# A change to a kernel

A Trainium2 kernel in raw Bass. Each change is traced through the code before it is run; then its result is given, and at the end why.

## The inputs

From the reference program:

~~~python
D_MODEL = 1024
BATCH = 1
SEQ = 256
DEPTH = 2
EPS = 1e-6
D_FF = -(-8 * D_MODEL // (3 * 256)) * 256
POOL_WINDOWS = (2, 4, 8, 16)
POOL_WIDTH = D_MODEL // 2
POOL_GROUP = POOL_WIDTH // len(POOL_WINDOWS)
HGRN_HEADS = 4
HGRN_DK = 128
HGRN_DV = (D_MODEL // 2) // HGRN_HEADS
HGRN_CHUNK = 64
HGRN_KW = HGRN_HEADS * HGRN_DK
HGRN_VW = HGRN_HEADS * HGRN_DV
HYB_IN = POOL_WIDTH + 2 * HGRN_KW + 2 * HGRN_VW
HYB_OUT = POOL_WIDTH + HGRN_VW
DIL_GROUPS = ((128, 1), (512, 4), (2048, 16))
ATT_HEADS_PER_GROUP = 8
ATT_HEAD_DIM = 64
ATT_GROUP_WIDTH = ATT_HEADS_PER_GROUP * ATT_HEAD_DIM
N_ATT_HEADS = len(DIL_GROUPS) * ATT_HEADS_PER_GROUP
ATT_QKV = 3 * len(DIL_GROUPS) * ATT_GROUP_WIDTH
ATT_OUT = ATT_GROUP_WIDTH
REL_BUCKETS = 32
REL_MAX_DIST = 2048
N_HYB = (DEPTH + 1) // 2
N_ATT = DEPTH // 2
D_MIX = D_MODEL
FOX_HEADS = 8
FOX_HEAD_DIM = 64
FOX_WIDTH = FOX_HEADS * FOX_HEAD_DIM
Q_BLOCK = 128
S5_WIDTH = D_MIX - FOX_WIDTH
S5_GROUP = 16
S5_STATE = 64
def setup_inputs(seed=0):
    out = dict(first_inputs(seed))
    for name, value in second_inputs(seed + 1).items():
        if name != "x":
            out[name + "_2"] = value
    return out
def setup_inputs(seed=0):
    import zlib
    import numpy as np
    out = dict(_drawn_inputs(seed))
    spreads = {}
    factors = {'s5_a_re_2': 64.0,
     's5_a_im_2': 33.464,
     's5_log_dt_2': 41.136,
     's5_b_re_2': 40.496,
     's5_b_im_2': 38.424,
     's5_c_re_2': 51.176,
     's5_c_im_2': 43.112,
     's5_b_glu_2': 52.529,
     'mlstm_conv_b_2': 27.375,
     'mlstm_i_bias_2': 36.987,
     'moe_b_group_2': 22.079,
     'moe_b_expert_2': 26.955}
    for name, (base, spread) in spreads.items():
        noise = np.random.default_rng([zlib.crc32(name.encode()), seed]).standard_normal(out[name].shape)
        drawn = base * np.exp(spread * noise) if base else spread * noise
        out[name] = jnp.asarray(drawn.astype(out[name].dtype))
    for name, factor in factors.items():
        out[name] = (out[name] * factor).astype(out[name].dtype)
    return out
~~~

## The kernel

This version passes the check below. Parts that the changes do not touch are left out, as marked.

~~~python
import math
from contextlib import ExitStack
import numpy as np
import concourse.bass as bass
from concourse import mybir
ALU = mybir.AluOpType
ACTF = mybir.ActivationFunctionType
F32 = mybir.dt.float32
F32R = mybir.dt.float32r
I32 = mybir.dt.int32
AX = mybir.AxisListType
P = 128
S = 256
# ... lines 14 to 22 left out
ARENA = 16128
# ... lines 24 to 29 left out
PARAM_COLS = [
    ("c", 8), ("npre", 32), ("adab", 96), ("pscale", 4), ("lbl", 4), ("onorm", 1),
# ... lines 32 to 35 left out
CONST_COLS = [("ident", 128), ("onesd", 128), ("causal", 128), ("hm", 896), ("hsel", 16), ("tt", 256),
# ... lines 37 to 39 left out
    out, at = {}, 0
# ... lines 41 to 46 left out
CO, CN = offsets(CONST_COLS)
AO, AN = offsets(AUX_COLS)
def weight_plan():
# ... lines 50 to 55 left out
        for at, count in ranges:
# ... lines 57 to 70 left out
    for l in range(2):
# ... lines 72 to 75 left out
        else:
# ... lines 77 to 80 left out
            def values(half):
                for g in range(3):
                    k("att_w_qkv", (0,), 3072 + g * 512 + half * 256)
            narrow(0)
            values(0)
            narrow(1)
            narrow(2)
            values(1)
            narrow(3)
            rows("att_w_out", 4)
        first["ffn", l] = len(out)
# ... lines 92 to 94 left out
    for l in range(2):
# ... lines 96 to 99 left out
        else:
            for kind, pair in MLS_ORDER:
                cols("odd_w_in_2", (1024 * "qkvo".index(kind) + pair * 256, 1))
            rows("odd_w_out_2", 8)
        first["moe", l] = len(out)
        for i in range(NJOB * 4 + 1):
            if i < NJOB * 4:
                for part in range(4):
                    out.append(("moe_w_gate_up", "m", (l, i // 4, i % 4), 0, part))
# ... lines 109 to 114 left out
PLAN, FIRST = weight_plan()
# ... lines 116 to 125 left out
    11: (("v", 3, 0), ("v", 3, 1)), 12: (("o", 2, 0),), 13: (("o", 2, 1),), 14: (("o", 3, 0),), 15: (("o", 3, 1),),
}
MLS_SILUS = {2: 1, 5: 2, 10: 3}
WIDE_FFN = (("ffn", 0),)
# ... lines 130 to 135 stand in the diff
    at = 1
    for p in range(2, 12):
        n, part = ADA_PARTS[p]
        if p == 5:
# ... lines 140 to 145 stand in the diff
            if 8 * p + k not in ADA_BEHIND_LEVELS:
                step.setdefault(pieces[k], []).append(8 * p + k)
# ... lines 148 to 155 stand in the diff
ADA_STEP, ADA_TOTAL, ADA_END = ada_plan()
ADA_FIRST = (0, 1, 12, 2, 3, 4, 13, 5, 6, 7, 14, 8, 9, 15, 10, 11)
ADA_BY_PE = (12, 13, 14, 15)
def ada_count(x):
    return x + 1 - sum(1 for y in ADA_BY_PE if y <= x)
def ada_places():
    piece = {x: n for n, xs in ADA_STEP.items() for x in xs}
    piece.update((x, 22) for x in ADA_BEHIND_LEVELS)
    place, count, before, load = [], [], [], {}
    times, last = {}, {}
    for x in range(96):
# ... lines 167 to 178 left out
        times[i] = times.get(i, 0) + 1
        place.append(i)
        count.append(times[i])
        before.append(last.get(i))
        if x >= 20:
            early = piece[x] - (9 if 24 <= x < 28 else 3 if 28 <= x < 32 else 8 if 32 <= x < 40 else 6)
            if 22 <= i < 28:
                early = max(early, FIRST["ffn", 0])
            load.setdefault(max(early, piece.get(before[x], 0)), []).append(x)
        last[i] = x
    return place, count, before, load
ADA_PLACE, ADA_COUNT, ADA_BEFORE, ADA_LOAD = ada_places()
def raw_plan():
    place, count, before = [], [], []
    last, times, near, far = {}, {}, 0, 0
    for n, (_, kind, _, _, _) in enumerate(PLAN):
# ... lines 195 to 201 left out
        times[x] = times.get(x, 0) + 1
        count.append(times[x])
        before.append(last.get(x))
        last[x] = n
# ... lines 206 to 210 left out
class Own:
    def __init__(self, e, sig):
        self.e, self.sig, self.last = e, sig, None
    def __call__(self, ins, sig=None):
# ... lines 215 to 217 left out
        self.last = (sig.sem, sig.n)
        return self.last
    def frees(self, ins, u):
        sem, n = u.free
        ins.then_inc(sem, 1)
        self.last = (sem, n)
        return self.last
    def wait(self, at=None):
        sem, n = at or self.last
# ... lines 227 to 229 left out
        self.b, self.fill, self.free, self.before, self.piece = b, fill, free, before, piece
class Ring:
    def __init__(self, base, fill, free):
        self.base, self.fill, self.free = base, fill, free
        size = len(fill)
        self.i, self.filled, self.freed, self.prior, self.uses = 0, [0] * size, [0] * size, [None] * size, {}
    def take(self, tag, piece, k=1, fill=None, free=None):
# ... lines 237 to 239 left out
        before = []
# ... lines 241 to 243 left out
        last = b + k - 1
        if fill is None:
            self.filled[last] += 1
            fill = (self.fill[last], self.filled[last])
        if free is None:
            self.freed[last] += 1
            free = (self.free[last], self.freed[last])
        u = Use(self.base + b, fill, free, before, piece)
# ... lines 252 to 254 left out
        self.uses[tag] = u
# ... lines 256 to 266 left out
        self.t, self.at, self.end = t, at, end
    def take(self, n):
        at = self.at
# ... lines 270 to 272 left out
def build(nc, a, out):
    ctx = ExitStack()
    with ctx:
# ... lines 276 to 285 left out
        PSA = ctx.enter_context(nc.psum_tensor("PSA", [P, 2048], F32))
        PSB = ctx.enter_context(nc.psum_tensor("PSB", [P, 2048], F32))
        XT = sb("XT", 2048)
        XHL = sb("XHL", 4096, F32R)
        GHF = plain("GHF", 2048)
        GH = sb("GH", 2048, F32R)
        GLF = plain("GLF", 2048)
        GL = sb("GL", 2048, F32R)
        ACC = sb("ACC", 1024)
        AD = sb("AD", 2048)
# ... lines 296 to 304 left out
        AR = sb("AR", ARENA)
        MC = sb("MC", 168)
        SM = sb("SM", 800)
        CT = sb("CT", CN)
# ... lines 309 to 319 left out
        s_sq, s_t2, s_xl, s_diag, s_mu = (sig(f"s_{n}_made") for n in ("sq", "t2", "xl", "diag", "mu"))
        s_xn, s_v, s_y, s_upd, s_fin = (sig(f"s_{n}_made") for n in ("xn", "v", "y", "upd", "fin"))
        s_gh, s_gl = sig("s_gh_made"), sig("s_gl_made")
        ring = Ring(0, [sig(f"s_bank{i}_filled").sem for i in range(4)], [sig(f"s_bank{i}_free").sem for i in range(4)])
# ... lines 324 to 330 stand in the diff
            return PR[0:p, at + a0:at + a0 + n]
        def cst(name, a0=0, n=None, p=P):
            at, w = CO[name]
            n = w - a0 if n is None else n
            return CT[0:p, at + a0:at + a0 + n]
        ident, onesd = cst("ident"), cst("onesd")
# ... lines 337 to 340 left out
        junk, diag = T2[:, :], v3(T2[:, 1792:2048], 2)
# ... lines 342 to 344 left out
        st_post, st_pre, st_ln = (MC[:, 96 + 24 * i:120 + 24 * i] for i in range(3))
        def bank(b, lo=0, hi=512, p=P, p0=0):
            t = PSA if b < 4 else PSB
            o = (b % 4) * 512
            return t[p0:p0 + p, o + lo:o + hi]
        def quarter(t, b):
            return t[:, 512 * b:512 * b + 512]
# ... lines 352 to 355 left out
        def row_of(i, k):
            return ident[0:k, i:i + 1].to_broadcast([k, P])
# ... lines 358 to 364 left out
        ends = sorted(list(FIRST.values())[1:] + [len(PLAN)])
# ... lines 366 to 370 left out
        GLB, at = {}, 0
        for name, n in (("hyb", 3), (("ffn", 0), NF), ("att", 2), (("ffn", 1), NF), ("fox", 4), (("moe", 0), NTURN),
# ... lines 373 to 378 left out
        r = Region(AR, 0, ARENA)
# ... lines 380 to 386 left out
        poolw = v3(T2[:, 0:512], 4)
        ada_at = [AD[:, 1024 * i:1024 * i + 1024] for i in range(2)]
        ada_at += [AR[:, x:x + 1024] for x in range(2048, 15360, 1024)] + [T1[:, 0:1024]]
        ada_at += [YH, AR[:, 13824:14848]]
# ... lines 391 to 397 stand in the diff
        r = Region(AR, 0, ARENA)
        btab = r.take(6144)
        aqf, akf = v3(r.take(3072), 12), v3(r.take(3072), 12)
        avt = v3(r.take(3072), 2)
        apts = [T2[:, 768:1536], r.take(768)]
        aSb = [T1[:, 0:768], T1[:, 768:1536], T2[:, 0:768]]
        aot = GHF[:, 1024:2048]
        r = Region(AR, 0, ARENA)
        YS, fqf, fuf = (v3(r.take(1024), 4) for _ in range(3))
        glu = [T2[:, 1024:1536], T2[:, 1536:2048], RS[:, 512:1024], ACC[:, 512:1024]]
        fkf, fvt = v3(r.take(1024), 4), v3(r.take(1024), 2)
        fcf, fcw = r.take(256)[0:8, :], r.take(256)[0:8, :]
        fot = AR[:, r.at + 256:r.at + 1280]
        fSb, fpts = [r.take(256) for _ in range(3)], [r.take(256) for _ in range(2)]
        fpr = v3(AR[:, r.at:r.at + 1024], 4)
# ... lines 413 to 417 left out
        r = Region(AR, 15312, ARENA)
        foxg, mlsg = v3(r.take(64), 8), r.take(128)
        blk, cblk = AR[:, 1024:2048], AR[:, 2048:3072]
        An_n = v3(AR[:, 3072:3584], 4)
# ... lines 422 to 425 left out
        sHr, Nn = v3(RS[:, 0:512], 4), v3(ACC[:, 0:512], 4)
# ... lines 427 to 430 left out
        fq_at, fk_at = (tuple(v3(x[:, 1024 * y:1024 * y + 1024], 4) for y in range(2)) for x in (GHF, GLF))
        r = Region(AR, 0, ARENA)
# ... lines 433 to 445 left out
        etmp = [AR[:, 15504 + 256 * x:15760 + 256 * x] for x in range(2)]
        ediag = v3(etmp[0], 2)
        r = Region(AR, r.at, 15376)
# ... lines 449 to 497 left out
        s_sil, s_acc, s_eout, s_xp = (sig(f"s_{n}_made") for n in ("sil", "acc", "eout", "xp"))
# ... lines 499 to 505 left out
        def _(e):
            taken = [0]
            def mm(o, l, r, start, stop, skip=False):
                return e.matmul(o, l, r, start=start, stop=stop, skip_group_check=skip)
# ... lines 510 to 513 left out
            def use(tag, k=1, of=ring, fill=None, free=None):
                u = of.take(tag, taken[0] - 1, k, fill, free)
                for sem, n in u.before:
                    e.wait_ge(sem, n)
                return u
            def busy(count, b=None):
                prior = ring.prior[ring.i]
                if prior and b is None:
# ... lines 522 to 539 stand in the diff
                    ada_total(ADA_TOTAL[n])
                taken[0] += 1
                e.wait_ge(s_lo.sem, n + 1)
                return n, hi_slot(n), lo_slot(n)
            def half_of_features(u, half, stage):
# ... lines 545 to 560 left out
            def wide_half(u, half, stage):
                n, h, l = piece()
                h, l = v3(h, 4), v3(l, 4)
                for f in range(2):
                    large_and_small = v3(bank(u.b + f), 2)
                    for k in range(4):
# ... lines 567 to 569 left out
                        mm(large_and_small, h[:, k, f * P:(f + 1) * P], xhl[:, :, kk, :], half == k == 0, kk == 7, skip=True)
                        t = mm(large_and_small[:, 1, :], l[:, k, f * P:(f + 1) * P], xh[:, kk, :], False, kk == 7, skip=True)
# ... lines 572 to 602 left out
            def down(i, made, first, last, bank_of=lambda b: 4 + b):
                n, h, l = piece()
                e.wait_ge(s_gl.sem, made)
                for b in range(4):
                    ts, fs = slice(b // 2 * P, b // 2 * P + P), slice(b % 2 * 512, b % 2 * 512 + 512)
                    t = mm3(bank(bank_of(b)), gh[:, i, ts], gl[:, i, ts], h[:, fs], l[:, fs], first, last)
                    if last:
                        t.then_inc(s_y.sem, 1)
                if not last:
                    t.then_inc(s_used.sem, 1)
            def down_by_tiles(rows, made, last, bank_of=lambda b: 4 + b, first=False, between=None):
                ps = []
                for m in range(2):
# ... lines 616 to 618 left out
                    for x, i in enumerate(rows):
                        end = last and x == len(rows) - 1
                        if m == 0:
                            ps.append(piece())
                            e.wait_ge(s_gl.sem, made[x])
                        n, h, l = ps[x]
# ... lines 625 to 632 left out
            def into_features(stage, src, by, ready, each=1):
                st = STAGE[stage]
                for j in range(8):
# ... lines 636 to 640 left out
                    for m in range(2):
                        to, part = bank(u.b, o + m * P, o + m * P + P), src[:, m * 1024 + j * P:m * 1024 + j * P + P]
                        t = e.transpose(to, part, ident) if by is None else mm(to, part, by[m], True, True)
                    if j % each == each - 1:
                        t.then_inc(u.fill[0], 1)
            def into_features_by_tiles(st, by, ready, between):
                us = [use(("tp", st, j), free=(s_t2.sem, 8 * st + j + 2)) for j in range(0, 8, 2)]
                for m in range(2):
                    e.wait_ge(*ready[m])
                    for j in range(8):
                        o, at = j % 2 * 256 + m * P, m * 1024 + j * P
                        to, part = bank(us[j // 2].b, o, o + P), XT[:, at:at + P]
                        t = e.transpose(to, part, ident) if by is None else mm(to, part, by[:, m, :], True, True)
                        if m and j % 2:
                            t.then_inc(us[j // 2].fill[0], 1)
                    if m == 0:
                        for _ in range(between):
                            mm(bank(4, 0, 256), ident, cst("hm", 0, 256), True, True)
            def pre(n):
# ... lines 660 to 666 stand in the diff
                    e.wait_ge(sem, n)
            def layer_norm(k):
                st = STAGE[STAGES[5 + k]]
                for m in range(2):
# ... lines 671 to 680 left out
                    if m == 0:
                        e.wait_ge(s_ta.sem, 8 * k + 4)
                        for _ in range(4):
                            mm(bank(5, 0, 256), ident, cst("hm", 0, 256), True, True)
            def layer_norm_and_logits(k):
                l = k // 2
                st = STAGE["moe", l]
                wr = v3(par("wr", l * 160, 160), 8)
                for m in range(2):
# ... lines 690 to 699 left out
                    if m == 0:
                        e.wait_ge(s_ta.sem, 8 * k + 1)
                        for _ in range(4):
                            mm(bank(5, 0, 256), ident, cst("hm", 0, 256), True, True)
# ... lines 704 to 710 left out
            def turn(i, src, n, made):
                u = use(("pt", i), 1 if n <= 4 else 2, of=pring)
                e.wait_ge(*made)
                for x in range(n):
                    t = e.transpose(bank(u.b + x // 4, (x % 4) * P, (x % 4) * P + P), src[:, x * P:(x + 1) * P], ident)
                t.then_inc(u.fill[0], 1)
            def turn_out(stage, src, tiles):
                us = [use((stage, "tf", f), free=(s_gl.sem, GLB[stage] + f // 2 + 1)) for f in range(0, 4, 2)]
                for m in range(2):
                    e.wait_ge(s_ot.sem, tiles + m + 1)
                    for f in range(4):
                        u = us[f // 2]
                        t = e.transpose(bank(u.b, f % 2 * 256 + m * P, f % 2 * 256 + m * P + P),
                                        src[:, m * 512 + f * P:m * 512 + (f + 1) * P], ident)
# ... lines 725 to 728 left out
            busy(14)
            shifts = use(("ada", 1), of=pring)
            e.wait_ge(s_csil.sem, 1)
            for x in ADA_BY_PE:
                if x == ADA_BY_PE[2]:
                    pre(0)
                if x == ADA_BY_PE[3]:
                    ada_total(0)
                e.wait_ge(s_ada[ADA_PLACE[x]].sem, 16 * ADA_COUNT[x])
                for f in range(8):
                    mm(bank(shifts.b, f, f + 1), ada_at[ADA_PLACE[x]][:, f * P:(f + 1) * P], csil[:, x - 8:x - 7],
# ... lines 740 to 746 stand in the diff
                features(("u", s), "hyb")
            for s in range(2):
                features(("q", s), "hyb")
            for s in range(2):
# ... lines 751 to 760 left out
            def level(li):
                e.wait_ge(s_lev.sem, li + 1)
                for half in range(2):
                    u = use(("lev", li, half), of=pring if li % 2 else ring)
# ... lines 765 to 783 left out
            busy(7)
# ... lines 785 to 791 left out
            e.wait_ge(*pring.uses["lev", 7, 1].free)
# ... lines 793 to 800 left out
            e.wait_ge(*gring.uses["ada", 3].free)
# ... lines 802 to 843 left out
            gated(("ffn", 0), NF, bias_rows)
# ... lines 845 to 850 left out
            def att_scores(i):
# ... lines 852 to 858 left out
                for g in (0, 2, 1) if qt else (0, 1, 2):
                    tile, o = g * 4 + h // 2, (h + g // 2) % 2 * 64
                    t = mm(PSA[:, at + g * n:at + g * n + n],
                           aqf[o:o + 64, tile, qt * P:qt * P + P], akf[o:o + 64, tile, 0:n], True, True, skip=True)
                t.then_inc(u.fill[0], 1)
            def att_value(i):
# ... lines 865 to 868 left out
                e.wait_ge(*pring.uses["pt", i].free)
# ... lines 870 to 882 left out
            def turn_heads(g):
                if g:
                    e.wait_ge(s_gl.sem, GLB["att"] + 1)
                for m in range(2):
                    e.wait_ge(s_ot.sem, 2 * g + m + 1 if g else 2)
                    for f in range(2):
                        at = m * 512 + (2 * g + f) * P
                        t = e.transpose(bank(4, f * 256 + m * P, f * 256 + m * P + P), aot[:, at:at + P], ident)
# ... lines 891 to 907 left out
            for i in range(16):
# ... lines 909 to 911 left out
                for x in ATT_BESIDE.get(i, ()):
# ... lines 913 to 926 left out
            def s5_blocks(at):
                for k, (where, src) in enumerate(((12, cblk), (18, blk), (21, blk2))):
                    if at == where:
                        e.wait_ge(s_s5b.sem, 1 + k)
                        for r in range(2):
                            u = use(("s5t", k, r))
                            for i in range(4):
                                t = e.transpose(bank(u.b, i * P, i * P + P), v4(src, 2, 4)[:, r, i, :], ident)
                            t.then_inc(u.fill[0], 1)
                if at == 24:
                    u = use("s5db")
                    e.wait_ge(*ring.uses["s5t", 0, 1].free)
                    for i in range(4):
                        for r in range(2):
                            for jj in range(4):
                                c = r * 512 + i * P + 32 * jj
                                t = mm(bank(u.b, 32 * i, 32 * i + 32, p=32, p0=32 * jj), blk[:, c:c + 32],
                                       CTt[r][:, i, 32 * jj:32 * jj + 32], r == 0, r == 1, skip=True)
# ... lines 945 to 980 left out
            def fox_value(i):
                h, qt = divmod(i, 2)
                e.wait_ge(*pring.uses["pt", 16 + i].free)
# ... lines 984 to 1003 left out
            def fox_scores(i):
# ... lines 1005 to 1010 left out
                t = mm(bank(u.b, 0, n), fq_at[h % 2][:, h // 2, qt * P:qt * P + P], fk_at[h % 2][:, h // 2, 0:n],
                       False, True, skip=True)
# ... lines 1013 to 1078 left out
            def moe(l):
                stage = ("moe", l)
                def gate_and_up(u, i, part):
# ... lines 1082 to 1084 left out
                    if j in (0, NJOB - 1):
                        tile = j // (NJOB - 1)
                        jh, jl = (x[:, :, tile * P:tile * P + P] for x in (xh, xl))
                        if i % 4 == 0 and part % 2 == 0:
                            e.wait_ge(s_xlj.sem, 4 * l + 2 * tile + part // 2 + 1)
                    else:
                        jh, jl = emix[(j - 1) % 2]
                        if i % 4 == part == 0:
                            e.wait_ge(s_mix.sem, 2 * (NJOB - 2) * l + 2 * j)
                    for k in range(2):
                        kk = 2 * part + k
                        t = mm3(bank(u.b), jh[:, kk, :], jl[:, kk, :], h[:, k, :], lo[:, k, :], kk == 0, kk == 7)
                    t.then_inc(used(n)[0], 1)
                def turn_product(i):
                    u = use((stage, "turned", i), free=(s_gl.sem, GLB[stage] + i + 1))
                    e.wait_ge(*ring.uses[stage, "gu", i].free)
                    for x in range(2):
                        t = e.transpose(bank(u.b, x * P, x * P + P), etmp[i % 2][:, x * P:x * P + P], ident)
# ... lines 1103 to 1124 left out
                def put_back(b, jobs):
                    u = ring.uses[stage, "back", b]
                    for j in jobs:
                        for low, made in enumerate((s_eout, s_eol)):
                            e.wait_ge(made.sem, 2 * NJOB * l + 2 * j + b % 2 + 1)
                            t = mm(bank(u.b), eperm[j][:, b // 2 * P:b // 2 * P + P], quarter(eouts[j][low], b % 2),
                                   j == low == 0, low == 1 and j == NJOB - 1, skip=True)
# ... lines 1132 to 1134 left out
                busy(4)
                gather(l, 0)
                busy(6)
                for i in range(NTURN + 1):
# ... lines 1139 to 1145 left out
                    if i < NTURN:
                        for part in range(1, 4):
                            gate_and_up(u, i, part)
# ... lines 1149 to 1177 left out
            def mls_project(kind, p, half):
                if half == 0:
                    free = (s_pad.sem, 4 * p + 2 * "qk".index(kind) + 2) if kind in "qk" else None
# ... lines 1181 to 1187 left out
            def mls_scores(i):
# ... lines 1189 to 1194 left out
                mm(bank(u.b, 256 + n - P, 256 + n), ident, cst("causal"), True, False, skip=True)
                t = mm(bank(u.b, 256, 256 + n), row_of(h, 8), mg[:, 0:n], False, True, skip=True)
                t.then_inc(u.fill[0], 1)
            def mls_value(i):
# ... lines 1199 to 1201 left out
                e.wait_ge(*pring.uses["pt", 32 + i].free)
# ... lines 1203 to 1215 left out
            for m in range(2):
                e.transpose(bank(u.b, m * 16, m * 16 + 8), mmr[:, m * P:(m + 1) * P], ident[0:8, 0:8])
                t = e.transpose(bank(u.b, m * 16 + 8, m * 16 + 16), mlf[:, m * P:(m + 1) * P], ident[0:8, 0:8])
# ... lines 1219 to 1222 left out
            for i in range(18):
# ... lines 1224 to 1231 left out
                for x in MLS_AT.get(i, ()):
# ... lines 1233 to 1243 left out
        def _(e):
            A = Own(e, s_act)
            high, known = [0], [0]
            def act(o, i, f, bias=0.0, scale=1.0, accum=None):
                if accum is None:
# ... lines 1249 to 1266 left out
            def square(out, src, sum_, bias=0.0):
                A(act(out, src, ACTF.Square, bias=bias, scale=1.0 / 32.0, accum=sum_), s_sq)
            def keep_features(st, j, scale, bias):
                u = ring.uses["tp", st, j - j % 2]
                filled(u)
                A(act(t2[:, j, :], bank(u.b, j % 2 * 256, j % 2 * 256 + 256), ACTF.Identity, bias=bias, scale=scale),
                  s_t2)
            def pre(n):
# ... lines 1275 to 1285 stand in the diff
                    keep_features(n, j, sc[:, j:j + 1], shift[:, j:j + 1])
            def post(n, stage):
                for b in range(4):
                    if b % 2 == 0:
                        hi_to(ends[n] + b)
                    e.wait_ge(s_y.sem, 4 * n + b + 1)
                    square(quarter(junk, b), bank(ring.uses["adown", b].b if n == 2 else 4 + b), st_post[:, b:b + 1])
            def layer_norm_by_tiles(k):
                hi_to(ends[4 + k] - 1 + LOOK)
                st = STAGE[STAGES[5 + k]] if k < 3 else None
                def squares(m):
                    e.wait_ge(s_mu.sem, 2 * k + m + 1)
                    square(PSB[:, m * 1024:m * 1024 + 1024], XT[:, m * 1024:m * 1024 + 1024], st_ln[:, 8 + m:9 + m],
                           st_ln[:, 6 + m:7 + m])
                def keep(m, j, each=2):
                    u = ring.uses["tp", st, m, j - j % each]
                    filled(u)
                    A(act(t2[:, j, m * P:m * P + P], bank(u.b, j % each * P, j % each * P + P), ACTF.Identity,
                          bias=par("lnb", k * 8 + j, 1), scale=par("lng", k * 8 + j, 1)), s_t2 if m else s_ta)
# ... lines 1305 to 1318 left out
            def keep_turned(i, n, dst, val):
                u = pring.uses["pt", i]
# ... lines 1321 to 1331 left out
            A(act(csil, par("c"), ACTF.Silu), s_csil)
# ... lines 1333 to 1337 left out
            for s in range(2):
                u = ring.uses["q", s]
                filled(u)
                A.frees(act(Qh[:, s * 512:(s + 1) * 512], bank(u.b), ACTF.Silu), u)
            for s in range(2):
# ... lines 1343 to 1345 left out
                A.frees(act(Kh[:, s * 512:(s + 1) * 512], bank(u.b), ACTF.Sigmoid, scale=-1.0), u)
            for s in range(2):
                u = ring.uses["pp", s]
                filled(u)
                act(YP[:, 2 * s, :], bank(u.b, 0, 256), ACTF.Copy, scale=par("pscale", 2 * s, 1))
                A.frees(act(YP[:, 2 * s + 1, :], bank(u.b, 256, 512), ACTF.Copy, scale=par("pscale", 2 * s + 1, 1)), u)
            A.wait()
            A(e.copy(gh[:, 0:4, :], YP), s_gh)
            for s in range(2):
# ... lines 1355 to 1357 left out
                A.frees(e.copy(hVt[:, :, s * 256:(s + 1) * 256], v3(bank(u.b), 2)), u)
            for s in range(2):
                u = ring.uses["g", s]
                filled(u)
                A.frees(act(Sg[:, s * 512:(s + 1) * 512], bank(u.b), ACTF.Silu), u)
            u = ring.uses["cross"]
            filled(u)
            A.frees(e.copy(A2, v3(bank(u.b), 4)), u)
# ... lines 1366 to 1374 left out
            def gate(stage, i):
# ... lines 1376 to 1379 left out
                if stage not in WIDE_FFN:
                    A.frees(act(tmp, v3(bank(u.b), 2), ACTF.Silu), u)
# ... lines 1382 to 1402 left out
            for i in range(NF):
                gate(("ffn", 0), i)
                high_of(("ffn", 0), i)
            post(1, ("ffn", 0))
            pre(2)
            def query(p, g):
                u = ring.uses["q", p, g]
                filled(u)
                A.frees(act(aqf[:, g * 4 + p, :], bank(u.b, 0, 256), ACTF.Copy, scale=0.125), u)
# ... lines 1412 to 1416 left out
            for i in range(17):
# ... lines 1418 to 1424 left out
                for kind, p, g in ATT_BESIDE.get(i, ()):
# ... lines 1426 to 1437 left out
            for i in range(NF):
                gate(("ffn", 1), i)
                if i == 0:
                    A(act(s_dt, par("ldt"), ACTF.Exp), s_s5a)
# ... lines 1442 to 1449 left out
                for k, where, dst in ((0, 4, CTt), (1, 6, BT), (2, 7, BT2)):
                    if i == where:
                        for r in range(2):
# ... lines 1453 to 1455 left out
                            A.frees(e.copy(dst[r], v3(bank(u.b), 4)), u)
                if i == 8:
                    u = ring.uses["s5db"]
                    filled(u)
                    A.frees(e.copy(DBt, v3(bank(u.b, 0, 128), 4)), u)
# ... lines 1461 to 1466 left out
                high_of(("ffn", 1), i)
            post(3, ("ffn", 1))
            for x in (GHF, GLF):
                A(act(v3(x[:, :], 16), ident.unsqueeze(1).to_broadcast([P, 16, P]), ACTF.Copy, scale=0.0))
# ... lines 1471 to 1518 left out
            for i in range(17):
                if i < 16:
# ... lines 1521 to 1526 left out
                    if i >= 3:
                        e.wait_ge(*pring.uses["pt", 16 + i - 3].fill)
# ... lines 1529 to 1544 left out
            for s in range(2):
                u = ring.uses["glu", s]
                filled(u)
                act(fqf[:, 2 * s, :], bank(u.b, 0, 256), ACTF.Sigmoid, bias=par("bglu", 2 * s, 1))
                A.frees(act(fqf[:, 2 * s + 1, :], bank(u.b, 256, 512), ACTF.Sigmoid, bias=par("bglu", 2 * s + 1, 1)), u)
# ... lines 1550 to 1554 left out
            def moe(l):
# ... lines 1556 to 1561 left out
                def placed(tile):
# ... lines 1563 to 1565 left out
                    A.frees(e.copy(etab[tile], bank(u.b, 256, 264)), u)
# ... lines 1567 to 1579 left out
                def keep_sums(j):
                    n = FIRST[stage] + 24 * j + (27 if j < NJOB - 1 else 23)
                    hi_to(n + LOOK)
                    for half in range(2):
# ... lines 1584 to 1587 left out
                        A(e.copy(quarter(eouts[j][0], half), bank(4 + 2 * (j % 2) + half)), s_eout)
                for m in range(2):
# ... lines 1590 to 1594 left out
                    A(e.copy(v3(T1[:, tile], 8), XT[:, tile].rearrange("p (q k) -> p k q", k=8)), s_xp)
# ... lines 1596 to 1650 left out
            def keep_gates(p):
                u = ring.uses["mo", p]
                filled(u)
                A.frees(e.copy(mog[:, 2 * p:2 * p + 2, :], v3(bank(u.b), 2)), u)
# ... lines 1655 to 1673 left out
            for i in range(17):
# ... lines 1675 to 1683 left out
                for kind, p, half in MLS_AT.get(i, ()):
                    if half and kind in "qk":
                        pad(p, "qk".index(kind))
                if i:
                    keep_turned(32 + i - 1, (i - 1) % 2 + 1, mpts[(i - 1) % 2], 32 + i - 2)
                for kind, p, half in MLS_AT.get(i, ()):
# ... lines 1690 to 1706 left out
        def _(e):
# ... lines 1708 to 1710 left out
            def ts(o, i, s1, s2, op0, op1=None):
                if op1 is None:
# ... lines 1713 to 1716 left out
            def tt(o, i, j, op):
                return e.tensor_tensor(o, i, j, op)
# ... lines 1719 to 1722 left out
            def lo_to(n):
                while low[0] <= min(n, KNOWN[known[0]]):
# ... lines 1725 to 1728 left out
                    for x in ADA_STEP.get(m, ()):
                        ada_step(x)
                    if m in ADA_END:
                        ada_end(ADA_END[m])
# ... lines 1733 to 1737 left out
                e.wait_ge(*u.fill)
            def stage_done(stage, j):
                lo_to(ends[STAGE[stage]] - 2 + LOOK)
                e.wait_ge(s_y.sem, 4 * STAGE[stage] + j + 1)
# ... lines 1742 to 1748 stand in the diff
                else:
                    e.wait_ge(s_adastep.sem, ada_count(x) - 1)
# ... lines 1751 to 1758 stand in the diff
                if part == 2:
                    e.wait_ge(s_gate.sem, 48 * (n + 1))
                    V.wait()
                    ps, o = (PSA if u.b < 4 else PSB), u.b % 4 * 512
                    V.frees(tt(RS[:, :], ps[:, o:o + 1024], RS[:, :], ALU.add), u)
                    V.wait()
                    for half in range(2):
# ... lines 1766 to 1772 stand in the diff
            def rsqrt(v, y, t, sig=None):
                c = math.sqrt(0.375)
                V.wait()
                V(ts(y.bitcast(I32), v.bitcast(I32), -0.5, RSQRT_SEED, ALU.mult, ALU.add))
# ... lines 1777 to 1816 left out
            def diagonals(y):
                V.wait()
                for m in range(2):
                    V(ts(diag[:, m, :], ident, y[:, m:m + 1], None, ALU.mult), s_diag)
            def split_features(st):
                at = [None] * 8
                for j in range(8 + 1):
                    if j < 8:
                        e.wait_ge(s_t2.sem, 8 * st + j + 1)
                        at[j] = V(e.tensor_copy(xh[:, j, :], t2[:, j, :]))
                    i = j - 1
                    if i >= 0:
# ... lines 1829 to 1834 stand in the diff
                    V(ts(diag[:, m, :], ident, y, -1.0, ALU.mult, ALU.mult), s_diag)
                lo_to(ends[n - 1] + 1)
                split_features(n)
            def post(n, stage):
                V.wait()
                for m in range(2):
                    if m == 0 or n in (1, 3):
                        lo_to(ends[n] + m)
                    for b in (2 * m, 2 * m + 1):
                        e.wait_ge(s_sq.sem, 8 * n + 4 + b + 1)
                        ps = bank(ring.uses["adown", b].b if n == 2 else 4 + b)
                        V(stt(quarter(T1, b), ps, -1.0, quarter(RS, b % 2), ALU.mult, ALU.mult))
                    y = negated_root(st_post, m, 8 * n + 6 + 2 * m)
                    V.wait()
                    for b in (2 * m, 2 * m + 1):
                        V(stt(quarter(XT, b), quarter(T1, b), y, quarter(XT, b), ALU.mult, ALU.add), s_xn)
# ... lines 1851 to 1853 left out
            def normed(k, y):
                e.wait_ge(s_lnrow.sem, 32 * (k + 1))
                for m in range(2):
                    tile = slice(m * 1024, m * 1024 + 1024)
                    V(stt(XT[:, tile], T1[:, tile], y[:, m:m + 1], ln_g, ALU.mult, ALU.mult))
                    yield
                    V.wait()
                    V(tt(XT[:, tile], XT[:, tile], ln_b, ALU.add), s_upd if m else s_upa)
                    yield
            def residual(k, b):
                sums = st_ln[:, 0:4]
                e.wait_ge(s_y.sem, 4 * (4 + k) + b + 1)
                ps = bank(ring.uses[("moe", k // 2), "back", b].b if k % 2 else ring.uses["mdown", b].b if k else 4 + b)
                V(e.scalar_tensor_tensor(out=quarter(XT, b), in0=quarter(XT, b), scalar=DN_ALPHA, in1=ps,
# ... lines 1868 to 1875 left out
            def layer_norm_by_tiles(k):
# ... lines 1877 to 1881 left out
                def centred(m, gain):
                    tile, by = slice(m * 1024, m * 1024 + 1024), nmu[:, m:m + 1]
                    if gain is None:
                        V(ts(T1[:, tile], XT[:, tile], by, None, ALU.add))
                    else:
                        V(stt(T1[:, tile], XT[:, tile], by, gain, ALU.add, ALU.mult))
# ... lines 1888 to 1893 left out
                def finished(m):
                    for b in (2 * m, 2 * m + 1):
                        V(stt(quarter(XT, b), quarter(T1, b), y[:, m:m + 1], quarter(ln_b, b % 2), ALU.mult, ALU.add),
# ... lines 1897 to 1899 left out
                for m in range(2):
# ... lines 1901 to 1908 left out
                    if k < 3:
                        V(ts((ediag if k == 1 else diag)[:, m, :], ident, y[:, m:m + 1], None, ALU.mult), s_diag)
# ... lines 1911 to 1927 left out
            V(tt(h_e0, par("lbl"), par("lbl"), ALU.subtract), s_e0)
# ... lines 1929 to 1931 left out
            diagonals(rms(st_pre, 4))
            for x in range(4, 12):
                ada_step(x)
            ada_end(0)
            ada_end(1)
# ... lines 1937 to 1950 left out
            for s in range(2):
                u = ring.uses["u", s]
                filled(u)
                V.frees(e.tensor_copy(U[:, 2 * s:2 * s + 2, 16:272], v3(bank(u.b), 2)), u)
# ... lines 1955 to 1988 left out
            total = Fh
            def halves(h):
                n = 1024 // h
                return (Qh.rearrange("p (n b c) -> p n b c", n=n, b=2), Kh.rearrange("p (n b c) -> p n b c", n=n, b=2),
                        total[:, 0:2 * n].rearrange("p (n b) -> p n b", b=2))
            levels = (0, 1, 2, 4, 8, 16, 32, 64)
            for li, h in enumerate(levels):
                us = [(pring if li % 2 else ring).uses["lev", li, half] for half in range(2)]
# ... lines 1997 to 2005 left out
                else:
# ... lines 2007 to 2010 left out
                    if nh < 128:
                        into = (tot_a if total is not tot_a else tot_b)[:, 0:1024 // nh]
                        V(tt(into, tv[:, :, 0], tv[:, :, 1], ALU.mult))
                        total = tot_a if total is not tot_a else tot_b
                for half, u in enumerate(us):
                    dst = Am[:, 4 * half:4 * half + 4, :]
                    if h == 0:
                        V.frees(tt(dst, v3(bank(u.b), 4), rep(ident, 4), ALU.mult), u)
                    else:
                        mask = cst("hm", (li - 1) * P, P).bitcast(I32)
                        V.frees(e.copy_predicated(dst, rep(mask, 4), v3(bank(u.b), 4)), u)
            ada_end(3)
# ... lines 2023 to 2027 left out
            V.frees(ts(v, bank(ss.b, 0, 256, p=4), 1e-6, None, ALU.add), ss)
            rsqrt(v, y, t, s_rh)
            e.wait_ge(*ring.uses["g", 1].free)
            V.frees(stt(YH, PSA[:, o.b * 512:o.b * 512 + 1024], par("onorm"), Sg, ALU.mult, ALU.mult), o)
# ... lines 2032 to 2111 left out
            for i in range(16):
# ... lines 2113 to 2118 left out
                if i >= 3:
                    e.wait_ge(*pring.uses["pt", i - 3].fill)
# ... lines 2121 to 2398 left out
                V(ts(r_tile, cst("tt", 0, NJOB), r_a, None, ALU.is_gt))
# ... lines 2400 to 2443 left out
                    V(ts(epick[tile][:, m * P:m * P + P], cst("tt", 0, P), r_q[:, m:m + 1], -float(P * tile),
                         ALU.subtract, ALU.is_equal), s_pick)
# ... lines 2446 to 2495 left out
            def conv(c):
# ... lines 2497 to 2501 left out
                acc, at = macc[c % 4], c % 4 // 2 * 8 + 2 * p + c % 2
# ... lines 2503 to 2540 left out
            for i in range(16):
# ... lines 2542 to 2547 left out
                if i >= 3:
                    e.wait_ge(*pring.uses["pt", 32 + i - 3].fill)
# ... lines 2550 to 2585 left out
        def _(e):
# ... lines 2587 to 2619 left out
            def load_ada(x):
                n, part = ADA_PARTS[x // 8]
# ... lines 2622 to 2632 left out
                e.dma_start(ada_at[i], a["ada_w"][n // 2, n % 2][k * P:(k + 1) * P, part * 1024:(part + 1) * 1024]).then_inc(
# ... lines 2634 to 2654 left out
            for m in range(2):
                e.dma_start(XT[:, m * 1024:(m + 1) * 1024], a["x"][m * P:(m + 1) * P, :]).then_inc(s_x.sem, 16)
# ... lines 2657 to 2698 left out
            for b in range(4):
                e.wait_ge(s_fin.sem, b + 1)
                e.dma_start(out[b // 2 * P:b // 2 * P + P, b % 2 * 512:b % 2 * 512 + 512], quarter(XT, b)).then_inc(
# ... lines 2702 to 2707 left out
        at, n = CO[name]
# ... lines 2709 to 2752 left out
        at, n = PO[name]
# ... lines 2754 to 2780 left out
    at = AO["relb"][0]
# ... lines 2782 to 2800 left out
~~~

## The check

Each version is built for the chip and then run in the instruction-level simulator with its race detector on. The run must end, and the outputs must be finite and agree with the reference within bounds. A version can fail by a data race, a semaphore race, a deadlock, NaN or inf, wrong values, a read of memory that it has not written, or a refusal by the build. The simulator fills memory that was never written with NaN and refuses most reads of bytes that still belong to an earlier tile.

## Change 1, to the kernel above

~~~diff
--- before.py
+++ after.py
@@ -130,6 +130,7 @@
 STAGES = list(FIRST)
 ADA_PARTS = [(0, 1), (0, 0), (1, 1), (0, 2), (1, 0), (2, 1), (2, 0), (1, 2), (3, 1), (3, 0), (2, 2), (3, 2)]
 ROWS_LOADED = 12
+ADA_AT_BORDER = {1: (4,), 2: (5, 6), 3: (8, 9)}
 ADA_BEHIND_LEVELS = (32, 33, 34, 35)
 def ada_plan():
     step, total, end = {}, {}, {}
@@ -140,6 +141,8 @@
             at = FIRST["ffn", 0] + 6
         if p == 10:
             at = FIRST["att"] + 2
+        if p == 11:
+            at = FIRST["ffn", 1]
         pieces = {3: (12, 12, 13, 13, 16, 17, 17, 18), 4: (22, 22, 22, 22, 23, 24, 25, 26),
                   9: (82, 83, 84, 85, 86, 87, 88, 88)}.get(p, range(at, at + 8))
         for k in range(8):
@@ -148,8 +151,10 @@
         last = pieces[7]
         if part == 2 and p != 3:
             last = max(last, FIRST[STAGES[n]] + ROWS_LOADED + 8)
-        total[last + 1] = p
-        if p != 3:
+        at_border = any(p in ps for ps in ADA_AT_BORDER.values())
+        if not at_border:
+            total[last + 1] = p
+        if p != 3 and not at_border:
             end[last + (2 if p == 4 else 3 if p < 4 else 4)] = p
         at = last + (4 if p < 5 else 5)
     return step, total, end
@@ -324,7 +329,7 @@
         pring = Ring(6, [sig(f"s_bank{i}_filled").sem for i in (6, 7)], [sig(f"s_bank{i}_free").sem for i in (6, 7)])
         gring = Ring(4, [sig(f"s_bank{i}_filled").sem for i in (4, 5)], [sig(f"s_bank{i}_free").sem for i in (4, 5)])
         def ada_ring(p):
-            return pring if p < 2 else gring if p == 3 else ring
+            return pring if p < 2 else gring if p in (3, 8) else ring
         def par(name, a0=0, n=None, p=P):
             at, w = PO[name]
             n = w - a0 if n is None else n
@@ -391,7 +396,9 @@
         ada_at += [AR[:, x:x + 1024] for x in range(1024, 5120, 1024)]
         ada_at += [AR[:, x:x + 1024] for x in range(7168, 13312, 1024)]
         ada_at += [AR[:, x:x + 1024] for x in (0, 5376)]
-        accs = (ACC[:, :], AR[:, 1024:2048])
+        gh_half, gl_half = GHF[:, 1024:2048], GLF[:, 1024:2048]
+        acc_of = {p: ACC[:, :] for p in range(12)}
+        acc_of.update({1: AR[:, 1024:2048], 5: gh_half, 6: AR[:, 13312:14336], 8: gl_half, 10: gh_half, 11: gh_half})
         tmp_at = {1: 15104, 3: 0}
         tmps = {j: [v3(AR[:, x + 512 * i:x + 512 * i + 512], 2) for i in range(2)] for j, x in tmp_at.items()}
         aux2 = AR[:, 6144:6144 + AN - 1024]
@@ -522,18 +529,21 @@
                     e.wait_ge(*prior)
                 for _ in range(count):
                     mm(bank(ring.base + ring.i if b is None else b, 0, 256), ident, CT[:, 0:256], True, True)
-            def ada_total(p):
+            def ada_total(p, at=0):
                 n, part = ADA_PARTS[p]
-                acc = accs[p == 1]
-                u = use(("ada", p), 2 if part == 2 else 1, of=ada_ring(p))
+                acc = acc_of[p]
+                if at == 0:
+                    use(("ada", p), 2 if part == 2 else 1, of=ada_ring(p))
+                u = ada_ring(p).uses["ada", p] if at == 0 else gring.uses["ada", 8]
                 e.wait_ge(s_adastep.sem, ada_count(8 * p + 7))
                 if part == 2:
                     for half in range(2):
                         t = mm(bank(u.b + half), onesd, acc[:, half * 512:half * 512 + 512], True, True)
                 else:
                     for f in range(8):
-                        t = mm(bank(u.b, f, f + 1), acc[:, f * P:(f + 1) * P], onesd[:, 0:1], True, True)
-                t.then_inc(u.fill[0], 1)
+                        t = mm(bank(u.b, at + f, at + f + 1), acc[:, f * P:(f + 1) * P], onesd[:, 0:1], True, True)
+                if p != 8:
+                    t.then_inc(u.fill[0], 1)
             def piece():
                 n = taken[0]
                 if n in ADA_TOTAL:
@@ -660,7 +670,18 @@
                 if n == 0:
                     into_features(STAGES[n], XT, (diag[:, 0, :], diag[:, 1, :]), [(s_diag.sem, 2)] * 2, 2)
                     return
-                busy(17 if n == 1 else 13, 4 if n == 3 else None)
+                if n == 1:
+                    ada_total(4)
+                    busy(13)
+                if n == 2:
+                    ada_total(5)
+                    busy(2)
+                    ada_total(6)
+                    busy(4)
+                if n == 3:
+                    ada_total(8)
+                    ada_total(9, 8)
+                    busy(6, 5)
                 into_features_by_tiles(n, diag, [(s_diag.sem, 2 * n + m + 1) for m in range(2)], 0)
             def wait_sums_read(stage):
                 for sem, n in psb_free(stage):
@@ -740,7 +761,7 @@
                        x == ADA_BY_PE[0] and f == 0, False, skip=True)
             e.wait_ge(s_adastep.sem, ada_count(15))
             for f in range(8):
-                t = mm(bank(shifts.b, f, f + 1), accs[1][:, f * P:(f + 1) * P], onesd[:, 0:1], False, f == 7, skip=True)
+                t = mm(bank(shifts.b, f, f + 1), acc_of[1][:, f * P:(f + 1) * P], onesd[:, 0:1], False, f == 7, skip=True)
             t.then_inc(shifts.fill[0], 1)
             e.wait_ge(s_rest.sem, 32)
             for s in range(2):
@@ -1275,11 +1296,13 @@
                 for b in range(4):
                     if n:
                         e.wait_ge(s_xn.sem, 4 * (n - 1) + b + 1)
-                    square((quarter(junk, 1) if b == 3 else bank(5 + b)) if n == 3 else bank(4 + b) if n else quarter(junk, b), quarter(XT, b), st_pre[:, b:b + 1])
+                    out = quarter(junk, b) if n == 0 else quarter(junk, b - 2) if n == 3 and b > 1 else bank((6 if n == 3 else 4) + b)
+                    square(out, quarter(XT, b), st_pre[:, b:b + 1])
                 shift, sc = MC[:, n * 24:n * 24 + 8], MC[:, n * 24 + 8:n * 24 + 16]
                 if n == 0:
                     hi_to(0)
-                e.wait_ge(*(ring if n else pring).uses["ada", ADA_PARTS.index((n, 0))].free)
+                shifts = pring.uses["ada", 1] if n == 0 else gring.uses["ada", 8] if n == 3 else ring.uses["ada", 2 * n + 2]
+                e.wait_ge(*shifts.free)
                 for j in range(8):
                     if n == 0 and j == 4:
                         hi_to(1)
@@ -1742,7 +1765,7 @@
             def ada_step(x):
                 p, k = divmod(x, 8)
                 i = ADA_PLACE[x]
-                acc, w = accs[p == 1], ada_at[i]
+                acc, w = acc_of[p], ada_at[i]
                 e.wait_ge(s_ada[i].sem, 16 * ADA_COUNT[x])
                 if k == 0:
                     V(ts(acc, w, csil_d[:, 0:1], None, ALU.mult), s_adastep)
@@ -1751,8 +1774,9 @@
                     V(stt(acc, w, csil_d[:, k:k + 1], acc, ALU.mult, ALU.add), s_adastep)
             def ada_end(p):
                 n, part = ADA_PARTS[p]
-                u = ada_ring(p).uses["ada", p]
-                if p == 4:
+                at = 8 if p == 9 else 0
+                u = gring.uses["ada", 8] if p == 9 else ada_ring(p).uses["ada", p]
+                if p in ADA_AT_BORDER.get(n, ()):
                     e.wait_ge(*u.fill)
                 else:
                     filled(u)
@@ -1766,7 +1790,11 @@
                         V(tt(quarter(RS, half), quarter(RS, half), post_row[half], ALU.mult))
                     return
                 m = MC[:, n * 24 + part * 8:n * 24 + part * 8 + 8]
-                V.frees(tt(m, bank(u.b, 0, 8), par("adab", n * 24 + part * 8, 8), ALU.add), u)
+                t = tt(m, bank(u.b, at, at + 8), par("adab", n * 24 + part * 8, 8), ALU.add)
+                if p == 8:
+                    V(t)
+                else:
+                    V.frees(t, u)
                 if part == 1:
                     V.wait()
                     V(stt(m, m, 1.0, par("npre", n * 8, 8), ALU.add, ALU.mult))
@@ -1829,6 +1857,8 @@
                         V.wait(at[i])
                         V(tt(xl[:, i, :], t2[:, i, :], xh[:, i, :].bitcast(F32), ALU.subtract), s_xl)
             def pre(n):
+                for p in ADA_AT_BORDER[n]:
+                    ada_end(p)
                 for m in range(2):
                     y = negated_root(st_pre, m, 8 * n + 2 + 2 * m)
                     V.wait()
~~~

### Trace

1. Hunks in order.
- `ADA_AT_BORDER = {1: (4,), 2: (5, 6), 3: (8, 9)}`; part 11 now starts at `FIRST["ffn", 1]`; border parts lose their `total` and `end` entries.
- `ada_ring`: part 8 goes to `gring` (banks 4, 5).
- `accs` becomes `acc_of`: part 1 in AR 1024; 5, 10 and 11 in `GHF[:, 1024:2048]`; 6 in AR 13312; 8 in `GLF[:, 1024:2048]`; the others in ACC.
- `ada_total(p, at)`: part 9 writes columns 8 to 15 of part 8's bank; part 8 does not increment the fill.
- PE `pre(n)`: totals are issued at the border, with shorter `busy` runs.
- ACT `pre(n)`: the junk outputs for n = 3 become banks 6, 7 and T2 quarters 0, 1; the wait moves to the shifts' `free`.
- DVE: `ada_step` uses `acc_of`, `ada_end` gets `at`, and `pre(n)` calls `ada_end` for the border parts.

2. Piece numbers. One piece holds 1024 columns per partition. The table for part 4 ends at 26 and fits `FIRST["ffn", 0]` = 28. FFN 0 with 22 row tiles takes 44 + 22 = 66 pieces, so the attention stage starts near 94. Attention takes 4608 columns: `narrow` is 6 pieces of 128 columns, `values` 6, four `narrow` and two `values` give 36, and `rows("att_w_out", 4)` makes 40. FFN 1 then starts near 134. The left-out plan lines could shift the absolute numbers; the offsets inside attention follow from the printed order.

3. Part schedule. Part 5: 34 to 41. Part 6: 46 to 53. Part 7: 58 to 65. Part 8: 70 to 77. Part 9: 82 to 88. Part 10: 96 to 103, with `last = max(103, 94 + 12 + 8) = 114` and its total at piece 115. Part 11: 134 to 141, total at 155. The accumulator of part 10 must therefore stay whole from attention piece 2 to piece 21.

4. Do `fill` and `free` balance for parts 8 and 9? `use(("ada", 8), 1, of=gring)` is called once, with one fill and one free. `if p != 8: t.then_inc(u.fill[0], 1)` gives one increment, from part 9. DVE `ada_end(8)` does `V(t)` and `ada_end(9)` does `V.frees(t, u)`: one free. Both wait on `u.fill`, which follows both totals because matmuls complete in program order. Balanced.

5. Do two totals in bank 4 damage each other? Each matmul has start and stop true, so nothing accumulates later. The Trainium skill's PSUM page states that a first matmul clears written bits, not data. Columns 0 to 7 survive the second set.

6. Does the ACT junk collide with bank 4 or 5 at n = 3? `bank((6 if n == 3 else 4) + b)` for b = 0, 1 gives banks 6 and 7; b = 2, 3 go to `quarter(junk, 0)` and `quarter(junk, 1)`. PE writes bank 4 with the totals and bank 5 with `busy(6, 5)`. They are disjoint. T2 quarters 0 and 1 are attention scratch, `aSb[2]` and part of `apts[0]`; ACT waits `s_xn` of post(2), which lies behind the attention output.

7. Does ACT pre(n) read the right shift? ADA_PARTS 4 = (1, 0), 6 = (2, 0), 9 = (3, 0), 8 = (3, 1). For n = 1 and 2, `ring.uses["ada", 2 * n + 2]` gives 4 and 6, the later of the pair in DVE order. For n = 3, part 9's `frees` comes after part 8's scale. At n = 2, DVE does part 5 then part 6, so the wait on 6 covers both. This closes.

8. Does DVE reach the border totals without a cycle? PE `ada_total(5)` waits `s_adastep`, raised by steps at pieces up to 41, long consumed. `ada_end` then waits a fill that needs those steps, the ring's own bank and PE's earlier work. No cycle shows.

9. Accumulator of part 6, AR 13312 to 14335: the refill slots end at 12288 + 1024 = 13312, `tmp_at[1]` starts at 15104, and attention's `avt` covers 12288 to 15359 but is written only from pre(2)'s features onward, behind PE's total. Nothing printed overlaps it.

10. Accumulator of part 9 in ACC: part 9 finishes at 88 and is read at pre(3). Parts 10 and 11 no longer use ACC, so it survives through attention as far as the printed lines show. Part 8 in the GLF half is live from 70 until pre(3); whether GLF shares bytes with GL is left out.

11. Accumulator of part 10 in `gh_half = GHF[:, 1024:2048]`. Who else uses those bytes in attention? The arena lines read `aot = GHF[:, 1024:2048]`, the same 1024 columns. `turn_heads` transposes `aot[:, at:at + P]` with `at = m * 512 + (2 * g + f) * P`, waiting `s_ot`. So attention outputs of every head and query tile land in the accumulator's bytes.

12. Is the first output written after the total at piece 115? Piece order: narrow(0) 94 to 99, values(0) 100 to 105, narrow(1) 106 to 111, narrow(2) 112 to 117. Heads 0 and 1, i = 0 to 3, need only pieces up to 105. The remaining projections are spread beside the loop by `ATT_BESIDE`, whose table is left out. Six narrow(1) pieces must be out by head 2 (i = 4); piece 115 is the fourth of narrow(2), needed only by head 4 (i = 8). An even spread of 21 groups puts it near i = 5.

13. When is the value of i = 0 finished? DVE waits `pring.uses["pt", i - 3].fill` from i = 3 on, a lag of two to three trips. Output 0 is written around i = 3, before or around the total's place on PE. Even where the total is placed first for some i, later writes have no wait on the total's matmuls except PE order through the value bank.

14. What orders PE's read against the output writes? `ada_total(10)` waits the ring's own banks, then `s_adastep` at `ada_count(87)`, met by piece 103. It has no wait on `s_ot`. The fill of part 10 is consumed by `ada_end` at `last + 4` = 118 on DVE, later than the first outputs. So output writes for the heads in flight and PE's read of `acc[:, half * 512:half * 512 + 512]` share bytes without a wait. Outputs already landed corrupt the gate row.

15. Part 11 shares those bytes too, from piece 134 on. DVE converts pieces ahead by `LOOK`, but `turn_heads(1)` feeds the output rows at 132 and 133, whose low halves DVE also makes. Less exposed, not closed by a printed line.

16. Weighing. Ring counts, banks, shifts and waits at the borders close. Part 10's accumulator lying on `aot` does not: one region serves both between attention pieces 2 and 21. The likely first report is an unordered PE read against an output write; if the chains happened to order them, the gate of stage 2 would be wrong instead. Only a left-out table that placed twelve projections before the first output would save it. The forecast is a data race.

Verdict before the run: it fails with a data race (chance of passing: 27 in 100).

### Result

The version passed the check.

## Why change 1 passed

A near version failed with a data race:

~~~text
PsumBankConflict: PSUM bank conflict (core 0): DVE READ(PSB) and the earlier PE WRITE(PSB) both use PSUM bank 4, partitions 0-31, and nothing orders them: the earlier instruction is PE instruction #2961 and engine DVE is only synchronized with PE instructions through #2955.
Prior Instruction I-3449 :  PE Matmult out=[dt.float32@PSB_set+256:[[2048, 128], [1, 256]]] in=[dt.float32@CT_set:[[1558, 128], [1, 256]], dt.float32@CT_set:[[1558, 128], [1, 128]]] start_tensor_calc=True stop_tensor_calc=True tile_size=(128, 128) tile_position=(0, 0) 
[cut]
~~~

From that version to this one:

~~~diff
--- before.py
+++ after.py
@@ -529,5 +529,5 @@
                     e.wait_ge(*prior)
                 for _ in range(count):
-                    mm(bank(ring.base + ring.i if b is None else b, 256, 512), ident, CT[:, 0:256], True, True)
+                    mm(bank(ring.base + ring.i if b is None else b, 0, 256), ident, CT[:, 0:256], True, True)
             def ada_total(p, at=0):
                 n, part = ADA_PARTS[p]
@@ -682,5 +682,5 @@
                     ada_total(8)
                     ada_total(9, 8)
-                    busy(6, 4)
+                    busy(6, 5)
                 into_features_by_tiles(n, diag, [(s_diag.sem, 2 * n + m + 1) for m in range(2)], 0)
             def wait_sums_read(stage):
@@ -1297,5 +1297,6 @@
                     if n:
                         e.wait_ge(s_xn.sem, 4 * (n - 1) + b + 1)
-                    square((quarter(junk, 1) if b == 3 else bank(5 + b)) if n == 3 else bank(4 + b) if n else quarter(junk, b), quarter(XT, b), st_pre[:, b:b + 1])
+                    out = quarter(junk, b) if n == 0 else quarter(junk, b - 2) if n == 3 and b > 1 else bank((6 if n == 3 else 4) + b)
+                    square(out, quarter(XT, b), st_pre[:, b:b + 1])
                 shift, sc = MC[:, n * 24:n * 24 + 8], MC[:, n * 24 + 8:n * 24 + 16]
                 if n == 0:
~~~

The place most easily broken is the border before stage 3. DVE reads bank 4 in `ada_end(8)` and `ada_end(9)` after a wait on the one fill that the last matmul of `ada_total(9, 8)` raises. PE goes straight on to its filler matmuls, which raise nothing DVE waits for.

The near version ran `busy(6, 4)`. The message shows it: a PE write at `PSB_set+256` is #2961, while DVE knows PE only through #2955. The difference is six, so #2955 is likely the fill and #2961 the last filler. Columns 256 to 511 did not help: by message and PSUM page alike, a collision goes by bank and quadrant, not by address.

Here `busy(6, 5)` puts the fillers in bank 5. That is safe only because the `out = ...` line also moves ACT's squares for n = 3 from banks 5, 6, 7 to banks 6, 7 and two T2 quarters. Back at columns 0 to 255, fillers left in bank 4 would also overwrite the shift columns.

The kernel before the change had fillers in bank 4 at n = 3, but the totals for parts 8 and 9 were then taken in `ring` at earlier pieces (78 and 89 in the trace's numbering, each one piece after the part's last step), not just before those fillers.

On a chip. No chip run of this version is shown, and a pass in the simulator leaves that open.

The trace in hindsight. Steps 13 and 14 went wrong. They took `aot` to be written trip by trip from about i = 3; the writing lines and `ATT_BESIDE` are not printed. The printed `turn_heads` waits, 2 for g = 0 and then 3 and 4, point to two signals per four heads, not one per trip.

Step 13 also set aside "except PE order through the value bank", which is an order: matmuls complete in program order, so an output that waits for a later value matmul is behind the total's read. Step 14's lack of a direct wait on `s_ot` therefore shows no race. The run found none on `aot`, nor the part 11 hazard of step 15. Step 16's forecast rests on these steps, and its "twelve projections" is a miscount: by step 12's own numbers only the nine pieces 106 to 114 stand between `values(0)` and the total at 115.

Step 6 found the banks disjoint but never named DVE as bank 4's reader beside the fillers, the pair that decides.

Step 9's "Nothing printed overlaps it" is false: `range(2048, 15360, 1024)` gives a slot at 13312, and `AR[:, 13824:14848]` overlaps too. Those users' order against part 6 is not fully printed.

To carry over. When filler matmuls follow a PSUM result on PE, check that their bank is neither the one another engine is about to read nor one that a third engine uses as scratch, unless something orders the two; disjoint columns do not separate them. Before calling shared bytes a race, check whether PE's program order already reaches the writer through a later fill.
